# A change to a kernel

A Trainium2 kernel in raw Bass. Each change is traced through the code before it is run; then its result is given, and at the end why.

## The inputs

From the reference program:

~~~python
D_MODEL = 2048
BATCH = 1
SEQ = 256
DEPTH = 2
GRID_W = 64
CTX_LEN = 256
Q_BLOCK = 128
ROPE_THETA = 10000.0
EPS = 1e-6
ALPHA = (2 * DEPTH) ** 0.25
BETA = (8 * DEPTH) ** -0.25
N_EVEN = (DEPTH + 1) // 2
N_ODD = DEPTH // 2
CONV_WIDTH = D_MODEL // 2
CONV_SIZE = 3
MLA_HEADS = D_MODEL // 256
MLA_Q_RANK = 512
MLA_KV_RANK = 512
MLA_NOPE = 128
MLA_ROPE = 64
MLA_V = 128
MIX_EVEN = CONV_WIDTH + MLA_HEADS * MLA_V
EVEN_IN = 3 * CONV_WIDTH + MLA_Q_RANK + MLA_KV_RANK + MLA_ROPE + MIX_EVEN
GQA_HEAD_DIM = 128
GQA_HEADS = D_MODEL // GQA_HEAD_DIM
GQA_KV_HEADS = GQA_HEADS // 4
GQA_GROUP = GQA_HEADS // GQA_KV_HEADS
MIX_ODD = GQA_HEADS * GQA_HEAD_DIM
ODD_IN = MIX_ODD + 2 * GQA_KV_HEADS * GQA_HEAD_DIM + MIX_ODD
DEPTH_2 = 1
W_BRANCH = D_MODEL // 2
N_BRANCH = 3
NA_HEADS = 16
NA_HEAD_DIM = W_BRANCH // NA_HEADS
NA_WIN_H = 8
NA_WIN_W = 16
POOL_WINDOWS = (2, 4, 8, 16)
POOL_GROUPS = len(POOL_WINDOWS)
POOL_GROUP_DIM = W_BRANCH // POOL_GROUPS
RWKV_LORA = 64
def setup_inputs(seed=0):
    out = dict(first_inputs(seed))
    for name, value in second_inputs(seed + 1).items():
        if name != "x":
            out[name + "_2"] = value
    return out
def setup_inputs(seed=0):
    import zlib
    import numpy as np
    out = dict(_drawn_inputs(seed))
    spreads = {}
    factors = {'ctx': 8.0,
     'c_ctx': 4.717,
     'b_mod': 8.0,
     'a_q_norm': 8.0,
     'a_w_qb': 8.0,
     'a_kv_norm': 8.0,
     'a_w_kvb': 4.69,
     'c_w_in': 3.213,
     'c_q_norm': 8.0,
     'c_k_norm': 8.0,
     'c_w_out': 3.177,
     'norm_g_2': 3.87,
     'b_mod_2': 3.977,
     'na_rpb_2': 200.0,
     'pool_scale_2': 14.931,
     'rw_w2_2': 8.0,
     'rw_k_k_2': 128.843,
     'rw_k_a_2': 4.744,
     'rw_lnx_g_2': 64.0,
     'rw_lnx_b_2': 200.0}
    for name, (base, spread) in spreads.items():
        noise = np.random.default_rng([zlib.crc32(name.encode()), seed]).standard_normal(out[name].shape)
        drawn = base * np.exp(spread * noise) if base else spread * noise
        out[name] = jnp.asarray(drawn.astype(out[name].dtype))
    for name, factor in factors.items():
        out[name] = (out[name] * factor).astype(out[name].dtype)
    return out
~~~

## The kernel

This version passes the check below. Parts that the changes do not touch are left out, as marked.

~~~python
import math
from contextlib import ExitStack
import concourse.bass as bass
from concourse import mybir
F32 = mybir.dt.float32
ALU = mybir.AluOpType
ACT = mybir.ActivationFunctionType
AX = mybir.AxisListType.X
ds = bass.ds
P = 128
D = 2048
SEQ = 256
W = D // 2
KD = D // P
# ... lines 15 to 39 left out
class FirstMods:
    def __init__(self, nc, st, name, w, x_sources, vectors):
# ... lines 42 to 52 left out
        self.loaded = [[nc.alloc_semaphore(f"{name}_loaded{s}{q}") for q in range(4)] for s in range(2)]
        self.x_loaded = [nc.alloc_semaphore(f"{name}_x_loaded{n}") for n in range(len(x_sources))]
        self.vec_loaded = nc.alloc_semaphore(f"{name}_vec_loaded")
# ... lines 56 to 62 left out
    def load(self, sp, c):
        for q in range(4):
            ks = slice(q * self.KQ, (q + 1) * self.KQ)
            sp.dma_start(self.wbuf[c % 2][:, ks, :], self.src[:, ks, c * NCH:(c + 1) * NCH]).then_inc(self.loaded[c % 2][q], 16)
    def run(self, ident, cond_tile, turned, cols, norm_cols, load_next, wait_zeros):
# ... lines 68 to 71 left out
        with ExitStack() as st:
# ... lines 73 to 76 left out
            rows_cleared, pick_ready, vec_turned, x_turned, read, copied, cols_turned, cols_ready = [
                nc.alloc_semaphore(f"{name}_{s}") for s in names]
# ... lines 79 to 91 left out
            def _(pe):
# ... lines 93 to 104 left out
                for c in range(self.n_chunks):
                    s = c % 2
                    for k in range(KD):
                        if k % self.KQ == 0:
                            pe.wait_ge(self.loaded[s][k // self.KQ], 16 * (c // 2 + 1))
# ... lines 110 to 175 left out
def rotate_heads(nc, name, items, cos_sin, gains=None, buffers=None, wait_source=None):
# ... lines 177 to 179 left out
    def make(st):
        if buffers:
            buf, tmp = buffers[0:2], buffers[2]
            cs = buffers[3][:, 0:4 * d].rearrange("p (j t d) -> p j t d", j=2, t=2)
            gb = buffers[3][:, 4 * d:6 * d].rearrange("p (j d) -> p j d", j=2)
        else:
            buf = [st.enter_context(nc.sbuf_tensor(f"{name}_x{s}", [P, big], F32)) for s in range(2)]
            tmp = st.enter_context(nc.sbuf_tensor(f"{name}_t", [P, big], F32))
# ... lines 188 to 191 left out
        tables, squared, rooted, done, half_made = [nc.alloc_semaphore(f"{name}_{s}")
                                                    for s in ("tables", "squared", "rooted", "done", "half_made")]
        loaded = [nc.alloc_semaphore(f"{name}_loaded{s}") for s in range(2)]
        stored = [nc.alloc_semaphore(f"{name}_stored{s}") for s in range(2)]
        n_tables = 2 + len(gains or [])
        def load(pool, n):
            arr, H = items[n][:2]
            if wait_source:
                wait_source(pool, n)
            pool.dma_start(buf[n % 2][:, :H * d].rearrange("p (h d) -> p h d", h=H), arr).then_inc(loaded[n % 2], 16)
        def gpsimd_program(pool):
# ... lines 203 to 209 left out
            for n, (arr, H, _d, tb, gl) in enumerate(items):
# ... lines 211 to 213 left out
                if 1 <= n < len(items) - 1:
                    pool.wait_ge(stored[(n - 1) % 2], 16 * ((n - 1) // 2 + 1))
                    load(pool, n + 1)
                pool.wait_ge(done, n + 1)
                pool.dma_start(arr, buf[n % 2][:, :H * d].rearrange("p (h d) -> p h d", h=H)).then_inc(stored[n % 2], 16)
            for n in range(2):
                pool.wait_ge(stored[n], 16 * ((len(items) + 1 - n) // 2))
        def vector_steps(v):
            v.wait_ge(tables, 16 * n_tables)
            for n, (arr, H, _d, tb, gl) in enumerate(items):
                v.wait_ge(loaded[n % 2], 16 * (n // 2 + 1))
                x = buf[n % 2][:, :H * d].rearrange("p (h d) -> p h d", h=H)
# ... lines 226 to 254 left out
                    yield
                    v.tensor_tensor(x, x, c, ALU.mult)
                    v.drain()
                    yield
                    v.tensor_tensor(x, x, t, ALU.add)
                v.drain()
                v.sem_inc(done, 1)
                yield
        return vector_steps, gpsimd_program
# ... lines 264 to 271 stand in the diff
        table = rows_t[:, 3, 6 * d:14 * d].rearrange("p (g j t d) -> p g j t d", g=2, j=2, t=2)
        stat = st.enter_context(nc.sbuf_tensor(f"{name}_stat", [P, 2, 4, hmax], F32))
# ... lines 274 to 285 stand in the diff
                pool.wait_ge(summed, n + 1)
                pool.tensor_tensor(stat[:, n % 2, 2, :H], stat[:, n % 2, 1, :H], half[:, :H], ALU.pow).then_inc(rooted, 1)
            def store(n):
                pool.wait_ge(done, n + 1)
                pool.dma_start(items[n][0], heads(buf[n], n)).then_inc(stored, 16)
            pool.memset(half[:, :], 0.5).then_inc(half_made, 1)
            pool.wait_ge(half_made, 1)
            all_dma(pool, [(cs[:, j, :, :], cos_sin[j].rearrange("(t p) d -> p t d", p=P)) for j in range(2)]
                    + [(gain[:, j, :], g.partition_broadcast(P)) for j, g in enumerate(gains)], tables)
            load(0)
            load(1)
            for n in range(0, len(items), 2):
                root(n)
                root(n + 1)
                if n + 2 < len(items):
                    load(n + 2)
# ... lines 302 to 308 stand in the diff
            for gi in range(2):
                for tb in range(2):
                    v.tensor_tensor(table[:, gi, 0, tb, :], cs[:, 0, tb, :], gain[:, gi, :], ALU.mult)
                    for part in range(4):
                        src = part ^ 1
                        v.tensor_tensor(table[:, gi, 1, tb, part * q:(part + 1) * q], cs[:, 1, tb, part * q:(part + 1) * q],
                                        gain[:, gi, src * q:(src + 1) * q], ALU.mult)
            v.drain()
        def sum_up(v, n):
            H = items[n][1]
            v.wait_ge(squared, n + 1)
            v.tensor_reduce(stat[:, n % 2, 0, :H], heads(squares[n % 2], n), AX, ALU.add)
            v.drain()
            v.tensor_scalar(stat[:, n % 2, 1, :H], stat[:, n % 2, 0, :H], 1.0 / d, EPS, ALU.mult, ALU.add).then_inc(summed, 1)
        def invert(v, n):
            H = items[n][1]
            v.wait_ge(rooted, n + 1)
            v.reciprocal(stat[:, n % 2, 3, :H], stat[:, n % 2, 2, :H]).then_inc(inverted, 1)
        def rotate(v, n):
            H, tb, gi = items[n][1:]
            x, t, q = heads(buf[n], n), heads(work, n), d // 4
# ... lines 330 to 344 left out
        def vector_steps(v):
            make_tables(v)
            for n in range(0, len(items), 2):
# ... lines 348 to 356 left out
        def scalar_steps(act):
            def square(n):
                act.wait_ge(loaded[n], 16)
                if n >= 2:
                    act.wait_ge(summed, n - 1)
                act.activation(heads(squares[n % 2], n), heads(buf[n], n), ACT.Square).then_inc(squared, 1)
            def scale(n):
                act.wait_ge(inverted, n + 1)
                x = heads(buf[n], n)
                for h in range(items[n][1]):
                    last = act.activation(x[:, h, :], x[:, h, :], ACT.Copy, scale=stat[:, n % 2, 3, h:h + 1])
                last.then_inc(normed, 1)
            for n in range(0, len(items), 2):
                for step in (square, scale):
                    for m in (n, n + 1):
# ... lines 372 to 378 stand in the diff
        block = st.enter_context(nc.Block())
        block.vector(vector_program)
        block.gpsimd(gpsimd_program)
def attention(nc, name, ident, loops, heads, q_tiles, parts, q_src, k_src, v_src, dv, out,
              scale, shared_k=False, bias=None, mask=None, key_tiles=None):
    UN = 4
    assert heads * q_tiles == UN
    kv = 1 if shared_k else heads
    key_tiles = key_tiles or [(0, 1, 2, 3)] * q_tiles
    no, ni = loops
    banks = []
    for p, w in enumerate(parts):
        banks.append((w, p, [("q", h, t) for h in range(heads) for t in range(q_tiles)]))
# ... lines 392 to 395 left out
    with ExitStack() as st:
        def sb(n, shape):
            return st.enter_context(nc.sbuf_tensor(f"{name}_{n}", shape, F32))
        qb = [[sb(f"q{h}{p}", [P, q_tiles, w]) for p, w in enumerate(parts)] for h in range(heads)]
        kb = [[sb(f"k{h}{p}", [P, 4, w]) for p, w in enumerate(parts)] for h in range(kv)]
        vb = [sb(f"v{h}", [P, 4, dv]) for h in range(kv)]
        bb = [sb(f"bias{h}", [P, q_tiles, 2 * P]) for h in range(heads)] if bias else None
# ... lines 403 to 409 left out
        (qk_loaded, v_loaded, bias_loaded, mask_loaded, transposed, t_copied, scored, maxed, exped, p_turned,
         p_copied, summed, scaled, stored) = [nc.alloc_semaphore(f"{name}_{s}") for s in (
             "qk_loaded", "v_loaded", "bias_loaded", "mask_loaded", "transposed", "t_copied", "scored", "maxed",
             "exped", "p_turned", "p_copied", "summed", "scaled", "stored")]
# ... lines 414 to 422 left out
        def qk_loads(o, i):
            return ([(qb[h][p][:, t0:t0 + a.shape[1], :], a) for h in range(heads) for p in range(len(parts))
# ... lines 425 to 431 left out
        def _(sp):
# ... lines 433 to 436 left out
            def body(o, i, it):
# ... lines 438 to 441 left out
                if bias:
                    wait(sp, maxed, it * UN)
                    all_dma(sp, [(bb[h][:, :, :], bias(o, i, h)) for h in range(heads)], bias_loaded)
# ... lines 445 to 483 left out
        def _(v):
            if bias:
                wait(v, mask_loaded, 16)
            def body(o, i, it):
# ... lines 488 to 493 left out
                if bias:
                    wait(v, bias_loaded, it * 16 * heads + 16 * heads)
# ... lines 496 to 537 left out
        def _(pool):
            def body(o, i, it):
                for u in range(UN):
                    wait(pool, scaled, it * UN + (u + 1))
                    pool.dma_start(out(o, i, u // q_tiles, u % q_tiles), ost[u][:, :]).then_inc(stored, 16)
                pool.wait_ge(stored, it * n_store + n_store)
                pool.sem_inc(out_free, 1)
            bodies(pool, body)
def short_conv(nc, name, proj, conv_w, out):
    def make(st):
# ... lines 548 to 551 left out
        taps_loaded, done = [nc.alloc_semaphore(f"{name}_{s}") for s in ("taps_loaded", "done")]
        loaded = [nc.alloc_semaphore(f"{name}_loaded{s}") for s in range(2)]
        stored = [nc.alloc_semaphore(f"{name}_stored{s}") for s in range(2)]
# ... lines 555 to 559 left out
        def gpsimd_program(pool):
# ... lines 561 to 563 left out
            for n in range(4):
                pool.wait_ge(done, n + 1)
                pool.dma_start(out(n), cb[n % 2][:, :]).then_inc(stored[n % 2], 16)
                pool.wait_ge(stored[n % 2], 16 * (n // 2 + 1))
                if n < 2:
                    load(pool, n + 2)
        def vector_program(v):
            v.wait_ge(taps_loaded, 48)
            for n in range(4):
                s = n % 2
                u = cc[s]
                v.wait_ge(loaded[s], 16 * 7 * (n // 2 + 1))
# ... lines 576 to 586 left out
class PartialMods:
    def __init__(self, nc, st, name, cond, chunks, n_buffers, n_pieces, n_acc=2):
# ... lines 589 to 592 left out
        self.loaded = [nc.alloc_semaphore(f"{name}_loaded{s}") for s in range(n_buffers)]
# ... lines 594 to 596 left out
    def load(self, pool, end):
        for h in range(self.issued, min(end, self.NP * len(self.chunks))):
# ... lines 599 to 602 left out
            pool.dma_start(self.wbuf[s][:, :, :], w.rearrange("(p k) n -> p k n", p=P)[:, ks, :]).then_inc(self.loaded[s], 16)
# ... lines 604 to 613 left out
    def vector_program(self, v):
        for i, (w, cset, out) in enumerate(self.chunks):
            if i >= self.NA:
                v.wait_ge(self.acc_stored[i % self.NA], 16 * (i // self.NA))
            for k in range(KD):
                h = self.NP * i + k // self.KP
                if k % self.KP == 0:
                    v.wait_ge(self.loaded[h % self.NB], 16 * (h // self.NB + 1))
# ... lines 622 to 631 left out
class ModRows:
    def __init__(self, nc, st, name, ident, jobs, n_cols_jobs, banks, turned_rows, part):
# ... lines 634 to 639 left out
        self.made, self.summed, self.copied, self.rows_loaded, self.added, self.turned, self.taken = [
            nc.alloc_semaphore(f"{name}_{s}") for s in ("made", "summed", "copied", "rows_loaded", "added", "turned", "taken")]
        self.loaded = [nc.alloc_semaphore(f"{name}_loaded{s}") for s in range(2)]
# ... lines 643 to 647 left out
    def load(self, eng, j):
# ... lines 649 to 651 left out
        eng.dma_start(self.part[j % 2][:src.shape[0], :, :], src.rearrange("p (a c) -> p a c", a=2)).then_inc(self.last_loaded if j == len(self.jobs) - 1 else self.loaded[j % 2], 16)
# ... lines 653 to 659 left out
    def sum(self, pe, j):
# ... lines 661 to 666 left out
        else:
            pe.wait_ge(self.loaded[j % 2], 16 * (j // 2 + 1))
# ... lines 669 to 681 left out
    def make(self, v):
# ... lines 683 to 755 left out
def mix_latents(nc, name, proj, I, rw, outlet):
    mixed, feat = rw["mixed"], rw["feat"]
    sources = outlet.taken
    def make(st):
# ... lines 760 to 764 left out
        vec_loaded, done = [nc.alloc_semaphore(f"{name}_{s}") for s in ("vec_loaded", "done")]
        loaded, stored = [[nc.alloc_semaphore(f"{name}_{s}{n}") for n in range(2)] for s in ("loaded", "stored")]
        PLACES = ((1, H_RK), (0, H_RR), (2, H_RV))
        def gpsimd_program(pool):
# ... lines 769 to 782 left out
            for n in range(2):
                pool.wait_ge(stored[n], 16 * 6)
        def vector_steps(v):
            v.wait_ge(vec_loaded, 64)
            for n in range(2):
                v.wait_ge(loaded[n], 16 * 9)
# ... lines 789 to 795 left out
def mix_context(nc, name, proj, I, rw, last_job):
    mixed, feat = rw["mixed"], rw["feat"]
    def make(st, rows_t, affine, gate, wait_copies):
# ... lines 799 to 802 left out
        vec_loaded, loaded, done, stored = [nc.alloc_semaphore(f"{name}_{s}") for s in ("vec_loaded", "loaded", "done", "stored")]
        def gpsimd_program(pool):
# ... lines 805 to 808 left out
            for m, tb in enumerate((2, 3)):
                r, rows = padded_row(tb), slice(tb * P, (tb + 1) * P)
                if m:
                    pool.wait_ge(stored, 16 * 4)
# ... lines 813 to 818 left out
            pool.wait_ge(stored, 16 * 8)
        def vector_steps(v):
            v.wait_ge(vec_loaded, 48)
            for m in range(2):
                v.wait_ge(loaded, 16 * 6 * (m + 1))
# ... lines 824 to 832 left out
class Store:
    def __init__(self, nc, st, jobs, n_slots):
# ... lines 835 to 845 left out
        self.quarter_read, self.tile_done, self.piece_read, self.piece_made = [
            nc.alloc_semaphore(f"store_{s}") for s in ("quarter_read", "tile_done", "piece_read", "piece_made")]
# ... lines 848 to 909 left out
class Outlet:
    def __init__(self, nc, st):
        self.stage = [st.enter_context(nc.sbuf_tensor(f"outlet_stage{n}", [P, NCH], F32)) for n in range(4)]
        self.stored = [nc.alloc_semaphore(f"outlet_stored{n}") for n in range(4)]
# ... lines 914 to 918 left out
    def wait_free(self, eng, t):
        if t >= 4:
            eng.wait_ge(self.stored[t % 4], 16 * (t // 4))
    def wait_stored(self, eng, count):
        for s in range(4):
            if count > s:
                eng.wait_ge(self.stored[s], 16 * ((count + 3 - s) // 4))
    def store(self, act, t, dst, width=NCH):
        act.dma_start(dst, self.stage[t % 4][:, :width]).then_inc(self.stored[t % 4], 16)
# ... lines 928 to 1089 left out
        before = sum(len(job[1]) * (job[0].shape[0] // P) for job in self.jobs[:n])
# ... lines 1091 to 1103 left out
class PairInputs:
    STEPS = (5, 6, 3, 7)
    def __init__(self, nc, name, buffer, sum_buffer, KT, T, low, high, sum_low, sum_high):
        self.buffer, self.sum_buffer, self.KT, self.T = buffer, sum_buffer, KT, T
        self.low, self.high, self.sum_low, self.sum_high = low, high, sum_low, sum_high
        self.made = nc.alloc_semaphore(f"{name}_made") if name else None
    def part(self, buffer, half, tb):
        k0 = half * self.KT // 2
        return buffer.rearrange("p (k t) -> p k t", t=self.T)[:, k0:k0 + self.KT // 2, tb * P:(tb + 1) * P]
    def tile(self, product, k, j):
        buffer, half, tbs = {1: (self.buffer, 0, self.low), 2: (self.buffer, 1, self.low), 4: (self.buffer, 1, self.high),
                             5: (self.sum_buffer, 0, self.sum_low), 6: (self.sum_buffer, 1, self.sum_low),
                             7: (self.sum_buffer, 0, self.sum_high), 3: (self.sum_buffer, 1, self.sum_high)}[product]
        a = (half * self.KT // 2 + k) * self.T + tbs[j] * P
        return buffer[:, a:a + P]
    def make(self, v, step):
        n = len(self.low)
        for j in range(n):
            x00, x01, x10 = self.part(self.buffer, 0, self.low[j]), self.part(self.buffer, 1, self.low[j]), self.part(self.buffer, 0, self.high[j])
            x11 = self.part(self.buffer, 1, self.high[j])
            s1, s2 = self.part(self.sum_buffer, 0, self.sum_low[j]), self.part(self.sum_buffer, 1, self.sum_low[j])
            s3, s4 = self.part(self.sum_buffer, 0, self.sum_high[j]), self.part(self.sum_buffer, 1, self.sum_high[j])
            if step == 0:
                v.tensor_tensor(s1, x10, x11, ALU.add).then_inc(self.made, 1)
            elif step == 1:
                v.wait_ge(self.made, j + 1)
                v.tensor_tensor(s2, s1, x00, ALU.subtract).then_inc(self.made, 1)
            elif step == 2:
                v.wait_ge(self.made, n + j + 1)
                v.tensor_tensor(s4, x01, s2, ALU.subtract).then_inc(self.made, 1)
            else:
                v.tensor_tensor(s3, x00, x10, ALU.subtract).then_inc(self.made, 1)
    def wait(self, pe, product):
        if self.made is not None and product in self.STEPS:
            pe.wait_ge(self.made, (self.STEPS.index(product) + 1) * len(self.low))
def project_pairs(nc, name, store, outlet, inputs, projections, side, n_banks=8):
    with ExitStack() as st:
        g = Ring(nc, st, f"{name}_g", store, [(w, tbs, inputs.tile, inputs.wait) for w, tbs, func, dst in projections], n_banks)
# ... lines 1142 to 1245 left out
def out_norm_pairs(nc, name, store, outlet, ident, mixed, mixed_buffer, rows_t, turned_in, spare, w_out, x_src, x_dst, gate_rows, gate_bias,
                   gain, bias, scale, shift, projections, side, rms=False):
    with ExitStack() as st:
        def sb(n, shape):
            return st.enter_context(nc.sbuf_tensor(f"{name}_{n}", shape, F32))
        NG = len(gate_rows)
# ... lines 1252 to 1259 left out
        def ready(n):
            def wait_ready(pe, product):
                tbs, inputs = jobs[n][1:]
# ... lines 1263 to 1266 left out
                inputs.wait(pe, product)
# ... lines 1268 to 1271 left out
        gate, affine, squares = sb("gate", [P, NG, D]), sb("affine", [P, 2, D]), sb("squares", [P, NCH])
# ... lines 1273 to 1275 left out
        before = outlet.take(sum(n_out))
        tp = [st.enter_context(nc.psum_tensor(f"{name}_tp{b}", [P, NCH], F32)) for b in range(4)]
        (pe_done, dve_done, act_done, vec_loaded, gate_made, centred, squared, varied, rooted, turned) = [
            nc.alloc_semaphore(f"{name}_{s}") for s in (
# ... lines 1280 to 1283 left out
        side_steps, side_gpsimd, side_scalar = side(st, rows_t, affine, gate, wait_copies)
# ... lines 1285 to 1399 left out
        def _(v):
# ... lines 1401 to 1436 left out
            def block_sums(key, step):
                inputs = sums_of[key]
# ... lines 1439 to 1618 left out
def features_and_project(nc, name, store, outlet, ident, proj, I, C, rw, act_tile, projections, mix, pool_w, pool_scale, pooled_to):
    feat, bonus = rw["feat"], rw["bonus"]
    G, GD, HALF = 4, W // 4, W // 2
    with ExitStack() as st:
# ... lines 1623 to 1638 left out
        mixed_loaded, stored = [[nc.alloc_semaphore(f"{name}_{n}{s}") for s in range(2)] for n in ("mixed_loaded", "stored")]
        lora_loaded = [nc.alloc_semaphore(f"{name}_lora_loaded{s}") for s in range(2)]
        (lora_w_loaded, vec_loaded, sums_loaded, lora_turned, lora_ready, pre_done, pre_biased, gates_ready, sums_done, exps_ready,
         feats_done, pool_loaded, scale_loaded, pooled, diffed, mapped, scaled, pool_stored, copied) = [
            nc.alloc_semaphore(f"{name}_{s}") for s in (
# ... lines 1644 to 1748 left out
        def _(v):
# ... lines 1750 to 1758 left out
            def features(i):
# ... lines 1760 to 1778 left out
                v.wait_ge(stored[d], n_stored(i))
# ... lines 1780 to 1813 left out
        def _(act):
# ... lines 1815 to 1826 left out
            def sums_(i):
# ... lines 1828 to 1832 left out
                act.wait_ge(stored[d], n_stored(i))
# ... lines 1834 to 1860 left out
        def _(pool):
# ... lines 1862 to 1889 left out
            def store(i):
# ... lines 1891 to 1893 left out
                pool.dma_start(feat[d, 0:6, rows, cs].rearrange("f t c -> t f c"), outs[d][:, 0:6, :]).then_inc(stored[d], 16)
                if n < 2:
                    pool.dma_start(feat[d, F_R, rows, cs], outs[d][:, 6, :]).then_inc(stored[d], 16)
                if n < 2 and d == 1:
                    pool.dma_start(bonus[rows, cs], work[:, 2, :]).then_inc(stored[d], 16)
# ... lines 1899 to 1904 left out
            pool.dma_start(sums[:, :, :, :], C["sums"].rearrange("d w s t -> s d w t")).then_inc(sums_loaded, 16)
# ... lines 1906 to 1922 left out
            for d in range(2):
                pool.wait_ge(stored[d], n_stored(16 + d))
            pool.wait_ge(pool_stored, 16 * G)
def latents_and_project(nc, name, store, outlet, ident, sources, scale, projections, side, sources_of):
    WL, KL = 512, 4
    with ExitStack() as st:
        def sb(n, shape):
            return st.enter_context(nc.sbuf_tensor(f"{name}_{n}", shape, F32))
        turned = sb("turned", [P, 8 * WL])
# ... lines 1932 to 1939 left out
        loaded = [nc.alloc_semaphore(f"{name}_loaded{n}") for n in range(8)]
        squared, rooted, scaled, filled, taken, copied = [nc.alloc_semaphore(f"{name}_{s}") for s in (
# ... lines 1942 to 1950 left out
        def _(sp):
            outlet.wait_stored(sp, sources_of)
            for n, src in enumerate(sources):
                sp.dma_start(x[n][:, :], src).then_inc(loaded[n], 16)
# ... lines 1955 to 1978 left out
        def _(v):
            def square(n):
                v.wait_ge(loaded[n], 16)
# ... lines 1982 to 2017 left out
        @block.gpsimd
        def _(pool):
            outlet.wait_stored(pool, out_of)
            for n in range(4):
                pool.wait_ge(loaded[n], 16)
            side_programs[1](pool)
CLOSING = 5
class Unit:
# ... lines 2026 to 2032 stand in the diff
        upper_form = sb("upper_form", [P, KD // 4, NCH]) if inputs and plan.gated else None
        def form_places(n):
            return [rows_t[:, 3, :].rearrange("p (k c) -> p k c", c=NCH), upper_form]
        g = Ring(nc, st, f"{name}_g", store, [(w, tbs, inputs.tile, inputs.wait) if inputs else (w, tbs, act_tile)
                                              for w, tbs, func, dst in projections], 4, form_places if inputs and plan.gated else None)
        out_of = outlet.take(0 if plan.gated else sum(4 if inputs else len(tbs) for w, tbs, func, dst in projections))
        prob, prob_t = [sb(f"prob{s}", [P, NCH]) for s in range(2)], [sb(f"prob_t{s}", [P, NCH]) for s in range(2)]
        ost = [] if plan.gated else [sb(f"ost{s}", [P, dv]) for s in range(4)]
        stat = sb("stat", [P, 4, 4])
        results = [x[:, :] for x in outlet.stage] + [rows_t[:, 2, n * NCH:(n + 1) * NCH] for n in range(4 if inputs and plan.gated else 0)]
# ... lines 2043 to 2045 left out
        (filled, turn_copied, scored, maxed, exped, p_copied, summed, scaled, zeroed, masked, mask_loaded, copied, gated,
         conv_loaded) = [
            nc.alloc_semaphore(f"{name}_{s}") for s in (
                "filled", "turn_copied", "scored", "maxed", "exped", "p_copied", "summed", "scaled", "zeroed", "masked",
                "mask_loaded", "copied", "gated", "conv_loaded")]
        loaded = [nc.alloc_semaphore(f"{name}_loaded{s}") for s in range(plan.slots)]
        out_stored = [nc.alloc_semaphore(f"{name}_out_stored{s}") for s in range(4)]
        rows = ModRows(nc, st, f"{name}_rows", ident, *mod_jobs[0:2], sc + tp, mod_jobs[2],
                       [rows_t[:, 2 * s:2 * s + 2, W:D] for s in range(2)]) if mod_jobs else None
# ... lines 2055 to 2063 left out
        job_units = [7 * g.product_units(n) if inputs else len(job[1]) * KD for n, job in enumerate(g.jobs)]
# ... lines 2065 to 2172 left out
        def _(pe):
# ... lines 2174 to 2178 left out
            def turn(item):
                n, i = item[1:]
                if i == 0:
                    pe.wait_ge(loaded[n % plan.slots], load_count(n))
# ... lines 2183 to 2238 left out
        def _(v):
# ... lines 2240 to 2304 left out
            def gate(t):
# ... lines 2306 to 2317 left out
            for item in dve_order:
# ... lines 2319 to 2337 left out
                elif item[0] == "gate":
                    gate(item[1])
# ... lines 2340 to 2401 left out
                    rows.evict(act, item[1])
                    if item[1] + 2 < len(rows.jobs) - 1:
                        rows.load(act, item[1] + 2)
            if rows:
                rows.all_stored(act)
        @block.gpsimd
        def _(pool):
            if first:
                first_programs[1](pool)
# ... lines 2411 to 2416 stand in the diff
                if plan.mask is None or n >= plan.groups:
                    return
                pool.wait_ge(loaded[n % plan.slots], load_count(n))
                if n == 0:
                    pool.wait_ge(mask_loaded, 16)
                for a in plan.biases(n):
                    last = pool.tensor_tensor(a, a, plan.mask, ALU.add)
                last.then_inc(masked, 1)
            load(0)
            if conv_src:
                for tb in ALL4:
                    pool.dma_start(rows_t[:, tb, 0:W], conv_src(tb)).then_inc(conv_loaded, 16)
# ... lines 2429 to 2451 left out
class LatentPlan:
    groups, slots, mask, gated = 8, 2, None, True
    def __init__(self, q_a, kv_a, proj, rows_t, tiled):
        self.q_a, self.kv_a, self.proj, self.rows_t, self.tiled = q_a, kv_a, proj, rows_t, tiled
# ... lines 2456 to 2480 left out
    def units(self, n):
        s, d = n % self.slots, n % 2
        units = []
        for t in ALL4:
            keys, rows = (ALL4 if t in LAT else (2, 3)), slice(t * P, (t + 1) * P)
            cols = slice(keys[0] * P, 4 * P)
            units.append(Unit([(self.qt[d][:, rows], self.kt[d][:, cols]), (self.qrt[d][:, rows], self.krt[:, cols])], P * len(keys),
                              [self.v[s][:, k, :] for k in keys], self.rows_t[:, t, W + n * P:W + (n + 1) * P]))
        return units
class GroupedPlan:
    groups, slots, mask, zeros, gated = 4, 2, None, (), True
    def __init__(self, proj, rows_t, tiled):
        self.proj, self.rows_t, self.tiled = proj, rows_t, tiled
# ... lines 2494 to 2519 left out
        self.proj, self.mix, self.C, self.tiled = proj, mix, C, tiled
# ... lines 2521 to 2551 left out
class Stream:
    def __init__(self, nc, st, name, store, outlet, act_tile, projections):
# ... lines 2554 to 2559 left out
        self.summed, self.evicted = [nc.alloc_semaphore(f"{name}_{s}") for s in ("summed", "evicted")]
# ... lines 2561 to 2604 left out
def rwkv_scan(nc, name, store, outlet, ident, C, rw, act_tile, projections, yo, y_stored):
    feat, scan = rw["feat"], rw["scan"]
    GW = HG * HD
    with ExitStack() as st:
# ... lines 2609 to 2623 left out
        pe_done, dve_done, act_done, pool_done = [
            [nc.alloc_semaphore(f"{name}_{s}{d}") for d in range(2)] for s in ("pe_done", "dve_done", "act_done", "pool_done")]
# ... lines 2626 to 2673 left out
        def loaded(eng, d, g, s):
            eng.wait_ge(raw_loaded[d][s % 2], 16 * N_PIECES * (2 * g + s // 2 + 1))
        @block.sync
        def _(sp):
            for c in chunks:
                sp.dma_start(masks[c, :, :, :], C["masks"][:, :, c, c].rearrange("d i s t -> s d i t")).then_inc(tables, 16)
                sp.dma_start(eye2[c, :], C["ident"][c, c]).then_inc(tables, 16)
# ... lines 2681 to 2954 left out
                        while t < tiles_by(max(0, visit_of[(g, s, "turned" if stage == "ft" else stage, d)] - 6)):
# ... lines 2956 to 2988 left out
def merge_and_out(nc, name, store, outlet, y_stored, ident, h_inputs, h_buffer, mix_src, gate_src, scan_src, bonus_src, logit_src, w_merge, w_branch,
                  w_out, x_src, gate_row, gate_bias, final_gain, lnx_gain, lnx_bias, result):
    with ExitStack() as st:
# ... lines 2992 to 3031 left out
        gate = pad[:, 4:6, :].rearrange("p a c -> p (a c)")
# ... lines 3033 to 3354 left out
def clear_semaphores(nc, since):
    nc.clear_and_free_semaphores(nc.allocated_since(since))
    nc.all_engine_barrier()
    return nc.snapshot_sems()
def build(nc, I, C, result, kind="Internal", upto=99):
    def dram(name, shape):
        return nc.dram_tensor(name, shape, F32, kind=kind).ap()
# ... lines 3362 to 3384 left out
    mark = nc.snapshot_sems()
    with ExitStack() as st:
        ident_t = st.enter_context(nc.sbuf_tensor("ident", [P, P], F32))
        turned = st.enter_context(nc.sbuf_tensor("turned", [P, KD * 4 * P], F32))
# ... lines 3389 to 3443 left out
        mark = nc.snapshot_sems()
# ... lines 3445 to 3454 left out
        stored = nc.alloc_semaphore("zeros_stored")
        n_zeros = 8
        with ExitStack() as s2:
            raw = s2.enter_context(nc.sbuf_tensor("cond_raw", [P, 2, 2, KD], F32))
            loaded, zeroed = [nc.alloc_semaphore(n) for n in ("cond_loaded", "zeroed")]
            block = s2.enter_context(nc.Block())
            @block.sync
            def _(sp):
                vecs = [I["c"][0, :], I["c_ctx"], I["c_2"][0, :], I["c_ctx_2"]]
                all_dma(sp, [(raw[:, j // 2, j % 2, :], c.rearrange("(p k) -> p k", p=P)) for j, c in enumerate(vecs)]
                        + [(ident, C["ident"])], loaded)
# ... lines 3466 to 3468 left out
            def _(pool):
# ... lines 3470 to 3472 left out
                all_dma(pool, [(proj_a[r:r + 1, 0:3072], zero[0:1, 0:3072]) for r in (0, gap, gap + 1, 2 * gap + 1)]
                        + [(proj_h[r:r + 1, H_RR:H_RG], zero[0:1, 0:3072]) for r in (0, gap, gap + 1, 2 * gap + 1)],
                        stored)
            @block.scalar
            def _(act):
                act.wait_ge(loaded, 80)
                act.activation(cond[:, :, :, :], raw.ap().rearrange("p s c k -> p s k c"), ACT.Silu)
        first_mods.run(ident, lambda k: cond[:, 0, k, :], turned[:, :], cols[0], norm_cols[:, :], store.load_first,
                       lambda pool: pool.wait_ge(stored, 16 * n_zeros))
# ... lines 3482 to 3487 left out
        mod_chunks = [(w[:, c * NCH:(c + 1) * NCH], l - 1, parts[l - 1][0:n, :, c * NCH:(c + 1) * NCH])
                      for chunks, n in ((range(8), 2), (range(8, 12), 1))
                      for l, w in ((1, I["w_mod"][1]), (2, I["w_mod_2"][0])) for c in chunks]
# ... lines 3491 to 3494 left out
        project(nc, "gemm_a", store, outlet, lambda k, tb: cond[:, 0, k, :] if tb == "gate" else xt(512)(k, tb), a_and_gate, mods_beside)
        mark = clear_semaphores(nc, mark)
        if upto < 1:
            return
        latents_and_project(nc, "lat", store, outlet, ident, [prow(proj_a, tb)[:, a:a + 512] for a in (A_Q, A_KV) for tb in ALL4],
                            lambda k, n: norm_cols[:, n // 4 * 4 + k:n // 4 * 4 + k + 1], lat_jobs,
                            short_conv(nc, "conv", proj_a, I["a_conv_w"][0], lambda tb: rows(mix_a, tb)), 8)
        mark = clear_semaphores(nc, mark)
        q_heads = q_a.rearrange("t (h c) -> t h c", h=8)
        rope_a = rotate_heads(nc, "rope_a",
                              [(q_heads[tb * P:(tb + 1) * P, :, 128:192], 8, 64, tb, None) for tb in LAT]
                              + [(prow(proj_a, tb)[:, A_ROPE:A_GATE].unsqueeze(1), 1, 64, tb, None) for tb in LAT],
                              (C["rope64"][0], C["rope64"][1]))
        def tiled(a):
            return a.rearrange("(t p) c -> p t c", p=P)
        mod_jobs = [(parts[l - 1, c, :, a:a + D], mods[l, c:c + 1, a:a + D]) for l in (1, 2) for c in range(2) for a in (0, D)]
        n_cols_jobs = len(mod_jobs)
        mod_jobs += [(gate_parts[c], mods[0, c:c + 1, 2 * D:]) for c in range(2)]
        mod_jobs += [(parts[l - 1, 0, :, 2 * D:], mods[l, 0:1, 2 * D:]) for l in (1, 2)]
# ... lines 3514 to 3531 left out
        rows_t = rows_layer.enter_context(nc.sbuf_tensor("rows_t", [P, 4, D], F32))
        attend_and_project(nc, "att_a", store, outlet, ident, LatentPlan(q_a, kv_a, proj_a, rows_t, tiled), 192 ** -0.5, 128, xt(512), a_gate,
                           160, 6, rope_and_mods, (mod_jobs, n_cols_jobs, turned_rows), rows_t,
                           lambda tb: rows(mix_a, tb))
        if upto < 2:
            return
        mark = clear_semaphores(nc, mark)
        layer_c = ExitStack()
        turned_c = layer_c.enter_context(nc.sbuf_tensor("turned_c", [P, KD * 4 * P], F32))
        def xc(k, tb):
            return turned_c[:, k * 512 + tb * P:k * 512 + (tb + 1) * P]
# ... lines 3543 to 3549 stand in the diff
        c_ctx = PairInputs(nc, "c_ctx", turned_c[:, :], turned[:, :], KD, 512, (2,), (3,), (2,), (3,))
        spare_a = turned_c[:, :].rearrange("p (k t) -> p k t", t=512)[:, 0:8, 0:256]
        out_norm_pairs(nc, "out_a", store, outlet, ident, [a_lat, a_ctx], turned, rows_t, turned_c, spare_a, I["a_w_out"][0], src0,
                       lambda tb: rows(x_a, tb), [mods[0, c, 2 * D:] for c in range(2)], I["b_mod"][0, 2 * D:], I["ln_g"][0], I["ln_b"][0],
# ... lines 3554 to 3562 stand in the diff
        h_lat = PairInputs(nc, "h_lat", turned[:, :], turned[:, :], KD, 512, (0,), (1,), (2,), (3,))
        def with_inputs(chunk):
            w, tbs, f, dst = chunk
            if not isinstance(w, tuple):
                return w, tbs, xt(512), dst
            return w, tbs, h_lat if tbs[0] == (0,) else h_ctx, dst
        spare_c = turned_c[:, :].rearrange("p (k t) -> p k t", t=512)[:, 0:8, 256:512]
        out_norm_pairs(nc, "out_c", store, outlet, ident, [c_mixed], turned_c, rows_t, turned, spare_c, I["c_w_out"][0],
                       lambda tb: rows(x_a, tb) if tb < 2 else rows(I["ctx_2"][0], tb - 2), lambda tb: rows(x_c, tb),
                       [mods[1, 0, 2 * D:]], I["b_mod"][1, 2 * D:], I["ln_g"][1], I["ln_b"][1], col(2, 1), col(2, 0),
                       [with_inputs(chunk) for chunk in h_first], mix_context(nc, "cmix", proj_h, I, rw, 3), rms=True)
# ... lines 3574 to 3577 left out
        mark = clear_semaphores(nc, mark)
        h_summed = PairInputs(nc, None, turned[:, :], turned[:, :], KD, 512, (0,), (1,), (2,), (3,))
        project_pairs(nc, "gemm_hq", store, outlet, h_summed, h_rest, mix_latents(nc, "rmix", proj_h, I, rw, outlet))
        if upto < 5:
            return
        attend_and_project(nc, "att_h", store, outlet, ident, NeighbourhoodPlan(proj_h, mix_h[0], C, tiled), 1.0, 64, xt(512), merge_early,
                           10, None)
        mark = clear_semaphores(nc, mark)
        features_and_project(nc, "feat", store, outlet, ident, proj_h, I, C, rw, xt(512), [(w, f, dst) for w, tbs, f, dst in h_gates],
                             C["pool_mix"], I["pool_w_2"][0], I["pool_scale_2"][0], mix_h[1])
        if upto < 7:
            return
        rwkv_scan(nc, "scan", store, outlet, ident, C, rw, xt(512), merge_late, yo, y_stored)
        if upto < 8:
            return
        mark = clear_semaphores(nc, mark)
        gates = (H_NG, H_PG, H_RG)
        merge_and_out(nc, "tail", store, outlet, y_stored, ident, h_summed, turned[:, :], lambda b, tb: rows(mix_h[b], tb),
# ... lines 3596 to 3598 left out
                      w[:, H_MERGE:], w_branch, I["w_out_2"][0], lambda tb: rows(x_c, tb),
                      mods[2, 0, 2 * D:], I["b_mod_2"][0, 2 * D:], I["final_g_2"], I["rw_lnx_g_2"][0], I["rw_lnx_b_2"][0],
                      lambda tb: rows(result[0], tb))
_INS = ["x", "c", "ctx", "c_ctx", "w_mod", "b_mod", "ln_g", "ln_b", "a_w_in", "a_conv_w", "a_q_norm", "a_w_qb",
        "a_kv_norm", "a_w_kvb", "a_w_out", "c_w_in", "c_q_norm", "c_k_norm", "c_w_out", "c_2", "ctx_2", "c_ctx_2",
# ... lines 3604 to 3606 left out
def constants(np):
    f = np.float32
    C = {"ident": np.eye(P, dtype=f)}
    t = np.arange(SEQ)
    pos = (np.floor(t / 64).astype(f), (t % 64).astype(f))
    for d in (64, 128):
# ... lines 3613 to 3619 left out
        C[f"rope{d}"] = np.stack([np.concatenate(c, 1), np.concatenate(s, 1)]).astype(f)
# ... lines 3621 to 3623 left out
    C["na_mask"] = np.where(seen, f(0), f(NEG_INF)).astype(f)
# ... lines 3625 to 3630 left out
    C["pool_mix"] = mix.astype(f)
    i = np.arange(P)
    same = (i[:, None] // W_CHUNK) == (i[None, :] // W_CHUNK)
    before, upto = i[:, None] < i[None, :], i[:, None] <= i[None, :]
    rate = -math.exp(-0.5)
    C["sums"] = np.stack([np.stack([same * m * rate for m in (b, u, ~u, np.ones_like(u))])
# ... lines 3637 to 3647 left out
def kernel(**inputs):
# ... lines 3649 to 3652 left out
    arrays, I, C = {}, {}, {}
    for name in _INS:
        arrays[f"in_{name}"] = np.ascontiguousarray(inputs[name])
        I[name] = nc.dram_tensor(f"in_{name}", arrays[f"in_{name}"].shape, F32, kind="ExternalInput").ap()
# ... lines 3657 to 3663 left out
    for name, a in made.items():
        arrays[f"const_{name}"] = a
        C[name] = nc.dram_tensor(f"const_{name}", a.shape, F32, kind="ExternalInput").ap()
# ... lines 3667 to 3670 left out
~~~

## The check

Each version is built for the chip and then run in the instruction-level simulator with its race detector on. The run must end, and the outputs must be finite and agree with the reference within bounds. A version can fail by a data race, a semaphore race, a deadlock, NaN or inf, wrong values, a read of memory that it has not written, or a refusal by the build. The simulator fills memory that was never written with NaN and refuses most reads of bytes that still belong to an earlier tile.

## Change 1, to the kernel above

~~~diff
--- before.py
+++ after.py
@@ -264,8 +264,12 @@
     return make
 def rotate_beside(nc, name, items, cos_sin, gains, waits):
     d, hmax = 128, max(i[1] for i in items)
+    stored = nc.alloc_semaphore(f"{name}_stored")
+    def wait_stored(eng):
+        eng.wait_ge(stored, 16 * len(items))
     def make(st, rows_t, affine, gate, wait_copies):
-        buf = [rows_t[:, 0, :], rows_t[:, 1, :]] + [gate[:, 0, 512 * n:512 * n + 512] for n in range(4)]
+        buf = ([rows_t[:, 0, :], rows_t[:, 1, :]] + [gate[:, 0, 512 * n:512 * n + 512] for n in range(2)]
+               + [rows_t[:, n, 0:512] for n in range(2)])
         work, squares = rows_t[:, 2, :], [affine[:, 0, :], affine[:, 1, :]]
         cs = rows_t[:, 3, 0:4 * d].rearrange("p (j t d) -> p j t d", j=2, t=2)
         gain = rows_t[:, 3, 4 * d:6 * d].rearrange("p (j d) -> p j d", j=2)
@@ -274,12 +278,14 @@
         half = st.enter_context(nc.sbuf_tensor(f"{name}_half", [P, hmax], F32))
         tables, half_made, squared, summed, rooted, inverted, normed, done = [nc.alloc_semaphore(f"{name}_{s}") for s in (
             "tables", "half_made", "squared", "summed", "rooted", "inverted", "normed", "done")]
-        loaded, stored = [nc.alloc_semaphore(f"{name}_loaded{n}") for n in range(len(items))], nc.alloc_semaphore(f"{name}_stored")
+        loaded = [nc.alloc_semaphore(f"{name}_loaded{n}") for n in range(len(items))]
         def heads(a, n):
             return a[:, :items[n][1] * d].rearrange("p (h d) -> p h d", d=d)
         def gpsimd_program(pool):
             def load(n):
                 wait_copies(pool, waits[n])
+                if n == 4:
+                    pool.wait_ge(stored, 32)
                 pool.dma_start(heads(buf[n], n), items[n][0]).then_inc(loaded[n], 16)
             def root(n):
                 H = items[n][1]
@@ -302,7 +308,7 @@
                     load(n + 3)
                 store(n)
                 store(n + 1)
-            pool.wait_ge(stored, 16 * len(items))
+            pool.wait_ge(stored, 64)
         def make_tables(v):
             q = d // 4
             v.wait_ge(tables, 16 * 4)
@@ -372,7 +378,7 @@
                         step(m)
                         yield
         return vector_steps, gpsimd_program, scalar_steps
-    return make
+    return make, wait_stored
 def alone(nc, side):
     with ExitStack() as st:
         vector_program, gpsimd_program = side(st)
@@ -2026,7 +2032,8 @@
     def __init__(self, score, n, values, out, bias=None):
         self.score, self.n, self.values, self.out, self.bias = score, n, values, out, bias
 def attend_and_project(nc, name, store, outlet, ident, plan, scale, dv, act_tile, projections, lead, last_source, first=None,
-                       mod_jobs=None, rows_t=None, conv_src=None, inputs=None):
+                       mod_jobs=None, rows_t=None, conv_src=None, inputs=None,
+                       wait_sources=None):
     with ExitStack() as st:
         def sb(n, shape):
             return st.enter_context(nc.sbuf_tensor(f"{name}_{n}", shape, F32))
@@ -2411,6 +2418,8 @@
             def load(n):
                 if n == last_source:
                     outlet.wait_stored(pool, out_of)
+                if n == 0 and wait_sources:
+                    wait_sources(pool)
                 if n < plan.groups:
                     all_dma(pool, plan.loads(n), loaded[n % plan.slots])
             def mask(n):
@@ -3543,7 +3552,7 @@
         items = [(rows(proj_c, tb)[:, a:a + 128 * h].rearrange("t (h c) -> t h c", h=h), h, tb, gi)
                  for a, h, gi in ((C_Q, 16, 0), (C_K, 4, 1)) for tb in LAT]
         items += [(rows(proj_c, tb)[:, C_K:C_V].rearrange("t (h c) -> t h c", h=4), 4, None, 1) for tb in (2, 3)]
-        rope_c = rotate_beside(nc, "rope_c", items, (C["rope128"][0], C["rope128"][1]), [I["c_q_norm"][0], I["c_k_norm"][0]], (5, 5, 6, 6, 7, 7))
+        rope_c, wait_rope_c = rotate_beside(nc, "rope_c", items, (C["rope128"][0], C["rope128"][1]), [I["c_q_norm"][0], I["c_k_norm"][0]], (5, 5, 6, 6, 7, 7))
         a_lat = PairInputs(nc, "a_lat", turned[:, :], turned_c[:, :], KD, 512, (0,), (1,), (2,), (3,))
         a_ctx = PairInputs(nc, "a_ctx", turned[:, :], turned_c[:, :], KD, 512, (2,), (3,), (2,), (3,))
         c_lat = PairInputs(nc, "c_lat", turned_c[:, :], turned[:, :], KD, 512, (0,), (1,), (0,), (1,))
@@ -3554,9 +3563,9 @@
                        col(1, 1), col(1, 0), [(w, tbs, c_lat if tbs[0] == (0,) else c_ctx, dst) for w, tbs, f, dst in c_first], rope_c)
         if upto < 2.5:
             return
-        mark = clear_semaphores(nc, mark)
         attend_and_project(nc, "att_c", store, outlet, ident, GroupedPlan(proj_c, rows_t, tiled), 128 ** -0.5, 128, None, c_gate, 16, 0,
-                           rows_t=rows_t, inputs=PairInputs(nc, None, turned_c[:, :], turned[:, :], KD, 512, (0,), (1,), (0,), (1,)))
+                           rows_t=rows_t, wait_sources=wait_rope_c,
+                           inputs=PairInputs(nc, None, turned_c[:, :], turned[:, :], KD, 512, (0,), (1,), (0,), (1,)))
         mark = clear_semaphores(nc, mark)
         c_mixed = PairInputs(nc, "c_mixed", turned_c[:, :], turned[:, :], KD, 512, (0,), (1,), (0,), (1,))
         h_ctx = PairInputs(nc, "h_ctx", turned[:, :], turned_c[:, :], KD, 512, (2,), (3,), (2,), (3,))
~~~

### Trace

1. The diff, hunk by hunk.
 - Hunk 1: `stored` moves from `make` to the top of `rotate_beside`. A helper `wait_stored` waits for `16 * len(items)`. `buf[4]` and `buf[5]` move from `gate[:, 0, 1024:2048]` to `rows_t[:, 0, 0:512]` and `rows_t[:, 1, 0:512]`.
 - Hunk 2: `loaded` stays one semaphore per item. `load(4)` gains `pool.wait_ge(stored, 32)`.
 - Hunk 3: the closing wait of `gpsimd_program` drops from `16 * len(items)` (96) to 64.
 - Hunk 4: `rotate_beside` returns the pair `make, wait_stored`.
 - Hunk 5: `attend_and_project` gains `wait_sources=None`.
 - Hunk 6: `load(0)` on the GpSimd queue calls `wait_sources(pool)`.
 - Hunk 7: the call site unpacks `rope_c, wait_rope_c`.
 - Hunk 8: `clear_semaphores` between `out_a` and `att_c` goes away, and `att_c` receives `wait_sources=wait_rope_c`.

2. Shapes of the new buffers. There are six items: two with 16 heads, two with 4 heads from `LAT`, and two with 4 heads from blocks 2 and 3. `heads(buf[n], n)` takes `items[n][1] * 128` columns: 2048 for items 0 and 1, 512 for the rest. `rows_t[:, 0, 0:512]` gives `[P, 512]`, so items 4 and 5 fit. `gate[:, 0, 512 * n:512 * n + 512]` for n in 0 and 1 serves items 2 and 3 as before. The operands remain SBUF slices with 128 partitions, so nothing becomes illegal for DMA, ScalarE or VectorE.

3. Can `load(4)` overwrite bytes that item 0 still uses? Pool program: `load(0)`, `load(1)`. Trip n=0: `root(0)`, `root(1)`, `load(2)`, `load(3)`, `store(0)`, `store(1)`. Trip n=2: `root(2)`, `root(3)`, then `load(4)`.
 At that point only stores 0 and 1 have been issued, and they supply exactly 32. A wait for 32 therefore needs both full increments. Each store was issued after `pool.wait_ge(done, n + 1)`, so the rotation of items 0 and 1 is over, and the store's read of `rows_t` is over once its full increment has arrived. `load(5)` is issued after that same wait. The reuse of `rows_t[:, 0:2, 0:512]` is ordered.

4. Does the wait for 32 deadlock? `store(0)` and `store(1)` precede it on the same queue and depend on `done` 1 and 2, which need only loads 0 and 1, roots 0 and 1 and the table work. Nothing for items 0 and 1 needs `load(4)`. It closes without a cycle in the printed lines.

5. The closing wait. Trip n=2 continues with `load(5)`, `store(2)`, `store(3)`. Trip n=4: `root(4)`, `root(5)`, no loads because 6 < 6 is false, then `store(4)` after `done` 5 and `store(5)` after `done` 6. Then `pool.wait_ge(stored, 64)`.
 How many increments have been issued by then? Six stores of 16, in total 96. After `load(4)` the first 32 are known to have arrived. The remaining 32 that the wait asks for can come from stores 2, 3, 4 and 5, which together supply 64.

6. Is there something between store 3 and store 5 that makes stores 2 and 3 finish first? `store(n)` waits for `done` only, and the printed `root` waits for `summed`. `load(4)` waits for 32, before stores 2 and 3 are issued. No printed line waits for `stored` 48 or 64 before `store(4)`. The compute chain for items 4 and 5 uses `loaded[4]`, `loaded[5]`, `squared`, `summed`, `rooted`, `inverted` and `normed`, and has no tie to stores 2 and 3. The middle lines of `rotate` and `vector_steps` are left out, but `stored` is waited for on the Pool queue in everything shown.

7. Does the queue order the four stores? All are issued from GpSimd. The Trainium skill's DMA page states that two DMAs through one engine or queue are not ordered in completion, and that nothing orders them across the 16 engines. It also states that with DMAs in flight sharing one semaphore, a later DMA's early engine completions can fill the count for an earlier one. So 64 can be reached with 2 and 3 still running, by a mixture of partial increments. The wait names no definite pair of stores.

8. What the count was evidently meant to protect: `gate` belongs to `out_norm_pairs`' `st` and is released when that function ends. Stores 2 and 3 read `gate[:, 0, 0:1024]`. With 64 met by a mixture, those reads may still run after the wait. Whether the ambiguity also has a memory consequence depends on the allocation of left-out buffers and on the block's end.
 The old wait for 96 equalled every issued increment, hence had only one way to be met. The other multi-DMA waits printed in this function, `tables` 16*4 and `loaded[n]` 16, likewise await all increments issued to that semaphore.

9. `wait_rope_c` in `load(0)` waits for 96, the full total, on the Pool queue before `all_dma(pool, plan.loads(0), ...)`. Later groups' loads follow on the same queue. That wait has one way to be met and orders the `proj_c` reads behind all six stores. It runs after the 64 wait, so it does not disambiguate that earlier wait.

10. The removed clear. `stored` must survive into `att_c`, which it does. `mark` keeps its older value, so the `clear_semaphores` after `att_c` covers both functions' semaphores, and by then 96 has been awaited. The barrier in `clear_semaphores` also goes; `project_pairs` to `att_h` and `features_and_project` to `rwkv_scan` run as neighbours with no clear either, and whether a block's end joins the engines lies in unprinted code. The semaphore total cannot be formed from the printed lines.

11. New name check: `wait_sources` defaults to `None`, so the other `attend_and_project` calls are unaffected. `rope_c` receives the `make` function, and `side(st, rows_t, affine, gate, wait_copies)` still matches it. The printed lines show only one caller of `rotate_beside`.

12. Weighing. The 32 wait and the 96 wait are exact. The 64 wait stands while up to four unordered 16-increments compete to supply 32, on every schedule, because nothing separates stores 2 and 3 from 4 and 5. It is met at the end of the side program in `out_a`, ahead of any reuse of `gate` by `att_c`. The forecast is a semaphore race at `pool.wait_ge(stored, 64)`; a data race on the released `gate` bytes and a semaphore shortage are weaker possibilities.

Verdict before the run: it fails with a semaphore race (chance of passing: 9 in 100).

### Result

The version failed with a semaphore race.

~~~text
SemaphoreRace: Pool (I-8224) waits for semaphore $116 rope_c_stored >= 64, which can be met by Pool (I-8208) (incremented it to 48), Pool (I-8210) (incremented it to 64) and also by Pool (I-8216) (incremented it to 80), Pool (I-8218) (incremented it to 96): on hardware the wait may pass after either.
~~~

## Trying a fix

Steps 5 to 7 of the trace found this fault: I-8208 and I-8210 are stores 2 and 3 (48, 64), I-8216 and I-8218 stores 4 and 5 (80, 96). The wait of I-8224 for 64 must stand before store 4 is issued.

~~~diff
--- before.py
+++ after.py
@@ -294,4 +294,6 @@
             def store(n):
                 pool.wait_ge(done, n + 1)
+                if n == 4:
+                    pool.wait_ge(stored, 64)
                 pool.dma_start(items[n][0], heads(buf[n], n)).then_inc(stored, 16)
             pool.memset(half[:, :], 0.5).then_inc(half_made, 1)
@@ -309,5 +311,4 @@
                 store(n)
                 store(n + 1)
-            pool.wait_ge(stored, 64)
         def make_tables(v):
             q = d // 4
~~~

Before store 4 exactly four stores have been issued, so 64 needs all of them, and the last two increments follow the wait. Reads of `gate` still end inside `out_a`, and `wait_rope_c` still takes all 96. No semaphore is added and no cycle appears, since stores 0 to 3 depend on nothing later. The remaining risk is a fault hidden behind this one, from the removed clear and barrier or from `rows_t` passing into `att_c` during stores 4 and 5. Chance of passing: 82 in 100.

The patched version passed the check.

The run confirms that with the 64 wait between stores 3 and 4 the check passes; the patched version was not run on a chip. The patch cures the fault with more order than needed: stores 4 and 5 no longer overlap stores 2 and 3. "must stand before store 4 is issued" is too strong, since a second semaphore for stores 4 and 5 would also make the closing wait exact.

## Why change 1 failed

The rule comes from the message and from the Trainium skill's DMA page: DMAs on one queue need not complete in order, and a later DMA's increments can fill an earlier one's count. The kernel before the change waited for all 96.

On a chip the wait could likewise pass with stores 2 and 3 still reading `gate`, which is released when `out_norm_pairs` ends. Whether those bytes are overwritten in time depends on allocation and block code that is left out, and was not run.

The trace in hindsight. Steps 5 to 7 decided it, and they hold. Step 8 is false in one place: "The other multi-DMA waits printed in this function, `tables` 16*4 and `loaded[n]` 16"; `load(n)` issues a single DMA on `loaded[n]`, so only `tables` counts several. Step 8's possible memory consequence rested on code that is not printed, as it said. Step 10 left open the dropped clear and the semaphore total; the patched version keeps the clear removed and adds no semaphore, so neither fails the check. The possible `gate` data race that step 12 names is closed in the patched version: its 64 wait covers stores 2 and 3 before the side program ends.

To carry over. When a wait on a DMA semaphore asks for less than the total of the increments that are not ordered after it, count the DMAs in flight that no earlier wait covers: if they supply more than is still needed, the wait names none of them, and separate semaphores for the groups, a full wait between them, as the wait for 32 in `load(4)` is, or a wait for the whole total, as before the change, cures it.
